# Hybrid block: latent attention, RWKV-style chunked recurrence, convolved gated feed-forward

A Trainium2 kernel in Tile, and a series of changes to it. Each change is traced through the code, then its result is given.

Dense weights stream through `wchunk` into `raw`, are split into `hi` and `lo` F32R tiles, and feed TensorE matmuls that accumulate in PSUM and are evacuated by ScalarE and VectorE. The eight recurrence blocks run as four pairs of `rw_pair` generators. A driver loop steps `old`, `cur` and `nxt` in that order on each pass, `nxt` unless it is held at HOLD or READY, both generators of a pair in the same step, and fills the gaps with `next(work, None)`. Pools give each tag a fixed number of slots, and a tile takes its slot at its first write, once all accesses to the slot's earlier tile are done. The framework inserts every semaphore from the recorded reads and writes.

## The inputs

The reference program's inputs, by name, type and shape:

~~~text
x: float32 [1, 256, 2048]
p: float32 [1, 1, 256, 256]
positions: int32 [1, 256]
pre_mix_norm: float32 [1, 2048]
w_in: float32 [1, 2048, 8544]
rw_mu: float32 [1, 3360]
rw_w0: float32 [1, 1024]
rw_w2: float32 [1, 64, 1024]
rw_a0: float32 [1, 1024]
rw_a2: float32 [1, 64, 1024]
rw_g2: float32 [1, 160, 1024]
rw_k_k: float32 [1, 1024]
rw_k_a: float32 [1, 1024]
rw_r_k: float32 [1, 16, 64]
rw_lnx_w: float32 [1, 1024]
rw_lnx_b: float32 [1, 1024]
mla_q_norm: float32 [1, 512]
mla_w_q_up: float32 [1, 512, 1536]
mla_kv_norm: float32 [1, 512]
mla_w_kv_up: float32 [1, 512, 2048]
w_branch_rw: float32 [1, 1024, 2048]
w_branch_mla: float32 [1, 1024, 2048]
w_out: float32 [1, 2048, 2048]
post_mix_norm: float32 [1, 2048]
pre_ffn_norm: float32 [1, 2048]
w_up: float32 [1, 2048, 11264]
conv_w: float32 [1, 3, 11264]
conv_b: float32 [1, 11264]
w_down: float32 [1, 5632, 2048]
post_ffn_norm: float32 [1, 2048]
w_ple: float32 [1, 256, 2048]
w_ple_gate: float32 [1, 2048, 2048]
ple_norm: float32 [1, 2048]
~~~

## The kernel

This version passes the check below. Parts that the changes do not touch are left out, as marked.

~~~python
from contextlib import ExitStack, nullcontext
from itertools import chain
import numpy as np
import concourse.bass as bass
import concourse.tile as tile
from concourse import mybir
F32 = mybir.dt.float32
F32R = mybir.dt.float32r
I32 = mybir.dt.int32
AF = mybir.ActivationFunctionType
ALU = mybir.AluOpType
AX = mybir.AxisListType
PSUM = bass.MemoryType.PSUM
P = 128
T = 256
D = 2048
KB = D // P
C = 64
NCH = T // C
NPAIR = 8
NFF = 44
WC = 1024
NH = 8
DS = float(np.exp(-0.5))
STEP, CHUNK, SUB = 2.4, 2.8, 1.56
NONE, READY, FREE, HOLD, AHEAD, TAIL = 0, 2, 3, 5, 6, 7
INV_FREQ = [1.0, 0.7498942017555237, 0.5623413324356079, 0.4216965138912201, 0.3162277638912201, 0.23713737726211548,
            0.17782793939113617, 0.1333521455526352, 0.10000000149011612, 0.0749894231557846, 0.05623413249850273,
            0.04216964915394783, 0.03162277489900589, 0.023713737726211548, 0.017782794311642647, 0.013335213996469975,
            0.009999999776482582, 0.007498942315578461, 0.005623413249850273, 0.0042169648222625256,
            0.003162277629598975, 0.0023713738191872835, 0.0017782794311642647, 0.0013335214462131262,
            0.0010000000474974513, 0.0007498941849917173, 0.000562341301701963, 0.0004216965171508491,
            0.0003162277571391314, 0.00023713737027719617, 0.00017782794020604342, 0.0001333521504420787]
_VEC = [("g_pre", 16), ("g_ffn", 16), ("mu", 27), ("w0", 8), ("a0", 8), ("k_k", 8), ("k_a", 8), ("r_k", 8),
        ("lnx_w", 8), ("lnx_b", 8), ("q_norm", 4), ("kv_norm", 4), ("cw0", 88), ("cw1", 88), ("cw2", 88), ("cb", 88)]
VO, _n = {}, 0
for _k, _w in _VEC:
    VO[_k] = _n
    _n += _w
NV = _n
_CST = [("ident", 128), ("bones", 128), ("gmask", 128), ("lm", 32), ("m16", 4), ("m32", 2), ("i16", 16),
        ("smask", 256), ("hsel", 2)]
_CSM = [("ones", 2), ("amask", 384), ("freq", 1)]
# ... lines 44 to 51 left out
NM = _n
def _consts():
    c, mc = np.zeros((128, NC_), np.float32), np.zeros((128, NM), np.float32)
    def put(k, a):
        d, o = (c, CO) if k in CO else (mc, MO)
        d[:, o[k]:o[k] + a.shape[1]] = a
    i = np.arange(128)
    put("ident", np.eye(128))
    blk = (i[:, None] // 64 == i[None, :] // 64)
    put("bones", blk * 1.0)
# ... lines 62 to 75 left out
    put("freq", np.tile(np.array(INV_FREQ, np.float32), 4)[:, None])
    return c, mc
_TWO_PI = 2.0 * np.pi
def _bits(v, n):
    m, e = np.frexp(v)
    return float(np.ldexp(np.floor(m * 2 ** n), e - n))
# ... lines 82 to 85 left out
MAGIC = 12582912.0
PIMAX = 3.1415925
def hybrid_block(tc, A):
# ... lines 89 to 95 left out
    cp = es.enter_context(tc.tile_pool(name="cp", bufs=1))
    cst = cp.tile([P, NC_], F32, name="cst")
    vec = cp.tile([P, NV], F32, name="vec")
    def V(k, i=0, n=1):
        return vec[:, VO[k] + i:VO[k] + i + n]
    def K(k, i=0, n=128):
        return cst[:, CO[k] + i:CO[k] + i + n]
    st = cp.tile([P, 64], F32, name="st")
    sp = es.enter_context(tc.tile_pool(name="sp", bufs=4))
    wp = es.enter_context(tc.tile_pool(name="wp", bufs=2))
    nch = [0]
    def wchunk(ap, k, keep=None):
        nch[0] += 1
        h, l = [], []
        with tc.high_priority(None if nch[0] > 8 else 0):
            raw = wp.tile([P, WC], F32, name="raw", bufs=3)
            nc.sync.dma_start(raw[:], ap)
            for c in range(0, WC, 512):
                if keep is None:
                    hi = wp.tile([P, 512], F32R, name="hi", bufs=5)
                    lo = wp.tile([P, 512], F32R, name="lo", bufs=5)
# ... lines 117 to 122 left out
        def cols(s):
            def at(i, c, n):
                c += i * (WC // k)
                return s[c // 512][:, c % 512:c % 512 + n]
            return at
        return cols(h), cols(l)
    def split(hi, lo, src):
        act(hi, src, AF.Copy)
        tt(out=lo, in0=src, in1=hi.bitcast(F32), op=ALU.subtract)
# ... lines 132 to 141 left out
    def fm3(ps, hi, lo, cols, mov, first, last):
        n, m = len(mov), len(cols)
        for i in range(n):
            for c, col in enumerate(cols):
                f, l = first and c == 0 and i == 0, last and c == m - 1 and i == n - 1
                mm(ps[:, c, :], hi(i, col, P), mov[i][:, 0:T], start=f, stop=False)
                mm(ps[:, c, :], hi(i, col, P), mov[i][:, T:2 * T], start=False, stop=False)
                mm(ps[:, c, :], lo(i, col, P), mov[i][:, 0:T], start=False, stop=l)
            yield 1
# ... lines 151 to 162 left out
    RA, RB = 1.681914091, 0.703952253
    def rsqrt(dst, v, w):
        t, p = w
        ts(out=dst.bitcast(I32), in0=v.bitcast(I32), scalar1=-0.5, scalar2=float(0x5F1FFFF9), op0=ALU.mult, op1=ALU.add)
        if dst.shape[1] == 1:
            ts(out=t, in0=dst, scalar1=dst, scalar2=v, op0=ALU.mult, op1=ALU.mult)
        else:
            tt(out=t, in0=dst, in1=dst, op=ALU.mult)
            tt(out=t, in0=t, in1=v, op=ALU.mult)
        stt(out=dst, in0=t, scalar=-RA / RB, in1=dst, op0=ALU.add, op1=ALU.mult)
        if dst.shape[1] == 1:
            ts(out=t, in0=dst, scalar1=dst, scalar2=v, op0=ALU.mult, op1=ALU.mult)
        else:
            tt(out=t, in0=dst, in1=dst, op=ALU.mult)
            tt(out=t, in0=t, in1=v, op=ALU.mult)
        ts(out=p, in0=t, scalar1=-0.375 * RB ** 5, scalar2=1.25 * RB ** 3, op0=ALU.mult, op1=ALU.add)
        tt(out=p, in0=p, in1=t, op=ALU.mult)
        stt(out=dst, in0=p, scalar=-1.875 * RB, in1=dst, op0=ALU.add, op1=ALU.mult)
    def rstd_col(dst, ss, n):
        v = sp.tile([P, 6], F32, name="rv")
        w = dst.shape[1]
        ts(out=v[:, 0:w], in0=ss, scalar1=1.0 / n, scalar2=1e-6, op0=ALU.mult, op1=ALU.add)
        rsqrt(dst, v[:, 0:w], (v[:, 2:2 + w], v[:, 4:4 + w]))
# ... lines 186 to 205 left out
    big = es.enter_context(tc.tile_pool(name="big", bufs=1))
    def act_tile(nm, o=0):
        t = big.tile([P, KB * 2 * T + 128], F32R, name=nm, tag="act")
        return [(t[:, x:x + T], t[:, x + T:x + 2 * T], t[:, x:x + 2 * T]) for x in range(o, o + KB * 2 * T, 2 * T)]
    def two(a, b):
        return bass.AP(a.tensor, a.offset, [a.ap[0], [b.offset - a.offset, 2], a.ap[1]])
    def row_tile(nm, s, shape=None, dt=F32):
        return big.tile(shape or [P, 2, D], dt, name=nm, tag=f"row{s}")
    def y_tile(nm):
        return row_tile(nm, 1, [P, 16 * T + 128], F32R)[:, 8:8 + 16 * T].rearrange("p (b t) -> p b t", b=8)
    uT = act_tile("uT", 8)
    psd = esp.enter_context(tc.tile_pool(name="psd", bufs=4, space=PSUM))
    pss = esp.enter_context(tc.tile_pool(name="pss", bufs=2, space=PSUM))
    nsm = [0]
    def small(nm, par=None):
        if par is None:
            par = nsm[0] % 2
            nsm[0] += 1
        return pss.tile([P, 512], F32, name=nm, tag=f"s{par}")
    xT = row_tile("xT", 0, [P, KB, T])
    def x_load(eng, kb, n):
        eng.dma_start(xT[:, kb:kb + n, :], A["xT"][kb // 4].rearrange("p (k t) -> p k t", k=4)[:, kb % 4:kb % 4 + n, :])
    def x_split(kb):
        g = V("g_pre", kb)
        act(uT[kb][0], xT[:, kb, :], AF.Copy, scale=g)
        stt(out=uT[kb][1], in0=xT[:, kb, :], scalar=g, in1=uT[kb][0].bitcast(F32),
            op0=ALU.mult, op1=ALU.subtract)
    def x_part(q):
        x_load(nc.sync, 4 * q, 4)
        for kb in range(4 * q, 4 * q + 4):
            x_split(kb)
    xn = row_tile("xn", 1)
    xr = A["x"].rearrange("(t p) d -> p t d", p=P)
    def stat_part(i):
        t, c = i // 2, slice(i % 2 * 1024, i % 2 * 1024 + 1024)
        x = xn[:, t, c]
        nc.sync.dma_start(x, xr[:, t, c])
        act(x, x, AF.Square, accum_out=st[:, i:i + 1])
    umov = [b[2] for b in uT]
    es_z = ExitStack()
    zp = es_z.enter_context(tc.tile_pool(name="zp", bufs=2, side="right"))
    es_e = ExitStack()
    mp = es_e.enter_context(tc.tile_pool(name="mp", bufs=1))
    mp.tile([P, 8], F32, name="off")
    def e1(nm, shape=None, dt=F32):
        return mp.tile(shape or [P, T], dt, name=nm, tag="e1", bufs=5)
    def e2(nm, shape=None, dt=F32):
        return mp.tile(shape or [P, 2 * T], dt, name=nm, tag="e2", bufs=17)
    def dense(mov, chunks, kc, ahead=None, cols=(0, P)):
        ps = psd.tile([P, 2, T], F32, name="d")
        n = len(chunks)
        for q, ap in enumerate(chunks):
            if ahead is not None:
                ahead(q)
            hi, lo = early.pop() if early else wchunk(ap, kc)
            yield from fm3(ps, hi, lo, cols, mov[kc * q:kc * q + kc], q == 0, q == n - 1)
        return ps
    def win_duo(i, ahead=None):
        return dense(umov, [A["w_in"][i, q] for q in range(4)], 4, ahead)
    def run(g):
        while True:
            try:
                next(g)
            except StopIteration as e:
                return e.value
    def weave(chains, work, units):
        due = 0.0
        while chains:
            chains = [g for g in chains if next(g, None) is not None]
            due += units
            while due >= 1.0:
                due -= 1.0
                next(work, None)
    def evac(out, ps, **k):
        with tc.high_priority():
            act(out, ps, AF.Copy, **k)
    def rw_mix(ps, i, dst, nb=2):
        with tc.high_priority():
            for c in range(nb):
                act(dst[:, c, :], ps[:, c, :], AF.Copy, scale=omu[:, i + c:i + c + 1])
                stt(out=dst[:, c, 1:T], in0=ps[:, c, 0:T - 1], scalar=V("mu", i + c), in1=dst[:, c, 1:T],
                    op0=ALU.mult, op1=ALU.add)
    def scaled(out, ps, nb=2):
        evac(out, ps)
        tt(out=out, in0=out, in1=rsb[:].unsqueeze(1).to_broadcast([P, nb, T]), op=ALU.mult)
    def bcast(col, dst):
        rb = e1("rb", [P, 2, P])
        for t in range(2):
            act(rb[:, t, :], col[:, t:t + 1].to_broadcast([P, P]), AF.Copy)
        rs = small("rs")
        for t in range(2):
            nc.tensor.transpose(rs[:, t * P:t * P + P], rb[:, t, :], ident)
        if dst is None:
            return rs[:, 0:T]
        act(dst, rs[:, 0:T], AF.Copy)
# ... lines 301 to 313 left out
    def latent_norm(z, pq, gain):
        s2 = sp.tile([P, 2], F32, name="s2")
        ss = sp.tile([P, 2], F32, name="ss")
# ... lines 317 to 334 left out
    raw = wp.tile([P, WC], F32, name="raw", bufs=3)
# ... lines 336 to 345 left out
    for c in range(2):
        x_split(c)
        hi = wp.tile([P, 512], F32R, name="hi", bufs=5)
        lo = wp.tile([P, 512], F32R, name="lo", bufs=5)
# ... lines 350 to 355 left out
    cm = mp.tile([P, NM], F32, name="cm")
    def KM(k, n=128, i=0):
        return cm[:, MO[k] + i:MO[k] + i + n]
    def first(q):
        if q:
            x_part(q)
    pos_i = e1("pos_i", dt=I32)
    def second(q):
        if q == 0:
            nc.sync.dma_start(cst[:, 0:P], A["cst"][:, 0:P])
        elif q == 1:
            nc.sync.dma_start(pos_i[:], A["positions"].partition_broadcast(P))
        elif q == 3:
            stat_part(0)
    def third(q):
        if q == 0:
            nc.sync.dma_start(cm[:], A["cm"])
        elif q % 2:
            stat_part(1 + q // 2)
    def fourth(q):
        if q == 0:
            nc.sync.dma_start(vec[:, KB:], A["vec"][:, KB:])
        elif q == 1:
            stat_part(3)
        elif q == 2:
            nc.sync.dma_start(cst[:, P:NC_], A["cst"][:, P:NC_])
# ... lines 382 to 396 left out
    cosT = mp.tile([P, T], F32, name="cosT")
    sinT = mp.tile([P, T], F32, name="sinT")
# ... lines 399 to 401 left out
    def reduce_by(dst, src, period, shift):
        nt = e1("nt")
        ts(out=nt[:], in0=src, scalar1=1.0 / (_TWO_PI * period), scalar2=shift, op0=ALU.mult, op1=ALU.add)
        ts(out=nt[:], in0=nt[:], scalar1=MAGIC, scalar2=None, op0=ALU.add)
        ts(out=nt[:], in0=nt[:], scalar1=MAGIC, scalar2=None, op0=ALU.subtract)
        for i, c in enumerate((PI1, PI2, PI3, PI4)):
            stt(out=dst, in0=nt[:], scalar=-c * period, in1=src if i == 0 else dst, op0=ALU.mult, op1=ALU.add)
# ... lines 409 to 418 left out
    hw0 = cp.tile([P, 8], F32, name="hw0")
    ha0 = cp.tile([P, 8], F32, name="ha0")
    oka = cp.tile([P, 8], F32, name="oka")
# ... lines 422 to 424 left out
    omu = cp.tile([P, 27], F32, name="omu")
# ... lines 426 to 431 left out
    LM = zp.tile([P, 7, T], F32R, name="LM", bufs=1)
    akv = latent(lat[2:4])
    ps = run(dense(umov, [A["w_in1"][q] for q in range(2)], 8, cols=(0,)))
    rsb = mp.tile([P, T], F32, name="rsb")
# ... lines 436 to 448 left out
    zz = [[zp.tile([P, 2, T], F32, name="z0")], [], [], []]
# ... lines 450 to 464 left out
    Q = [slice(32 * i, 32 * i + 32) for i in range(4)]
    for i in (0, 2):
        ts(out=sinT[Q[i]], in0=sinT[Q[i]], scalar1=-1.0, scalar2=None, op0=ALU.mult)
    kpe = [mp.tile([P, T], F32, name=f"kpe{i}") for i in range(2)]
# ... lines 469 to 478 left out
    def up2(ap, lat):
        ps = yield from dense(lat, [ap], 4)
        o = e2("upo", [P, 2, T])
        evac(o[:], ps[:])
        return o
    def u_part(q):
        for kb in range(4 * q, 4 * q + 4):
            stt(out=xT[:, kb, :], in0=xT[:, kb, :], scalar=V("g_pre", kb), in1=rsb[:], op0=ALU.mult, op1=ALU.mult)
        for kb in range(4 * q, 4 * q + 4, 2):
            split(*(two(uT[kb][x], uT[kb + 1][x]) for x in range(2)), xT[:, kb:kb + 2, :])
    qp = []
    for j in range(2):
# ... lines 491 to 495 left out
        a = mp.tile([P, 2, T], F32, name=f"qp{j}")
# ... lines 497 to 501 left out
    for g in range(2):
        pv = [[psd.tile([P, 512], F32, name=f"dv{t}", tag="d")] for t in range(2)]
# ... lines 504 to 510 left out
    SC = float(192.0 ** -0.5)
    mix = row_tile("mix", 0, [P, KB, T])
    ymla = y_tile("ymla")
    def attention(h, q, k):
        pr = []
        for qi in range(2):
# ... lines 517 to 523 left out
            m = mp.tile([P, 4], F32, name="m", bufs=4)
# ... lines 525 to 546 left out
    def rw_in(q, zz, blocks=range(3)):
        for b in blocks:
            ps = yield from win_duo(5 + 3 * q + b)
            z = zp.tile([P, 2, T], F32, name=f"z{b}")
            rw_mix(ps, 3 + 8 * b + 2 * q, z[:])
            zz.append(z)
    rw0 = chain(rw_in(0, zz[0], (1, 2)), rw_in(1, zz[1], (0,)))
    qk = []
    def qk_up(g):
        q = yield from up2(A["w_q"][g], cq)
        k = yield from up2(A["w_kv"][g], ckv)
        qk.append((q, k))
    run(qk_up(0))
    for g in range(4):
        def work(g=g):
            if g < 3:
                yield from qk_up(g + 1)
            for _ in range(12):
                next(rw0, None)
                yield 1
# ... lines 567 to 571 left out
    def branch_mla(j):
        pb = yield from dense(ym, [A["w_bm"][j, q] for q in range(2)], 4)
        evac(mix[:, 2 * j:2 * j + 2, :], pb[:], scale=0.5)
# ... lines 575 to 577 left out
    ep = es_e.enter_context(tc.tile_pool(name="ep", bufs=1))
    Xbs, krs = [[ep.tile([P, NCH, 2, C], F32, name=f"{nm}{i}") for i in range(2)] for nm in ("Xb", "kb")]
    for n in Xbs + krs:
        nc.gpsimd.memset(n[:], 0.0)
    rp16 = ep.tile([P, 16, 2 * NCH * 16], F32, name="rp16")
    nc.gpsimd.memset(rp16[:, 15, :], 1.0)
    def bc(ap, n):
        return ap.unsqueeze(1).to_broadcast([P, n, P])
    def rw_pair(J, j, k, r, v):
        par = j % 2
        def e1(nm, shape=None, dt=F32):
            return ep.tile(shape or [P, T], dt, name=nm, tag=f"e1{par}", bufs=7)
        def e2(nm, shape=None, dt=F32):
            return ep.tile(shape or [P, 2 * T], dt, name=nm, tag=f"e2{par}", bufs=3)
        def small(nm):
            return pss.tile([P, 512], F32, name=nm, tag=f"s{par}")
        c4 = lambda ap: ap.rearrange("p (c n) -> p c n", c=NCH)
        heads = ((0, slice(0, 64)), (1, slice(64, 128)))
        lwr = ep.tile([P, 4, P], F32, name="lwr", tag="lwr", bufs=2)
        nc.scalar.dma_start(lwr[:], A["w_lora"][j].rearrange("p (a n) -> p a n", a=4))
        yield NONE, STEP
        lws = ep.tile([P, 2, P], F32R, name="lws", tag="lws", bufs=2)
# ... lines 600 to 602 left out
        yield NONE, STEP
        pwa = small("pw")
        pw, pa = pwa[:, 0:T], pwa[:, T:2 * T]
        for x, o in enumerate((pw, pa)):
            mm(o, lws[:, x, :], LM[:, x, :], start=x == 0, stop=False)
            mm(o, lws[:, x, :], LM[:, 2 + 4 * x, :], start=False, stop=x == 1)
        yield NONE, STEP
        cs = e1("cs")
        ld = e1("ld")
        act(ld[:], pw, AF.Tanh, bias=hw0[:, j:j + 1], scale=0.5)
        act(ld[:], ld[:], AF.Copy, scale=-0.5 * DS, bias=-0.5 * DS)
        nc.vector.tensor_tensor_scan(cs[:], K("smask", 0, T), ld[:], 0.0, ALU.mult, ALU.add)
        yield NONE, STEP
        a = e1("a")
        act(a[:], pa, AF.Tanh, bias=ha0[:, j:j + 1], scale=0.5)
        act(a[:], a[:], AF.Copy, scale=0.5, bias=0.5)
        yield NONE, STEP
        pp = ep.tile([P, NCH, C + 1], F32, name=f"pp{par}", bufs=2)
        nc.gpsimd.memset(pp[:, :, 0:1], 1.0)
        act(pp[:, :, 1:C + 1], c4(cs[:]), AF.Exp)
        pin = e1("pin")
        act(pin[:], cs[:], AF.Exp, scale=-1.0)
        yield NONE, STEP
        kk = e1("kk")
        act(kk[:], k, AF.Copy, scale=V("k_k", j))
        yield NONE, STEP
        sq = e1("sq1")
        act(sq[:], kk[:], AF.Square)
        yield NONE, STEP
        pq = small("pq")
        for t in range(2):
            mm(pq[:, 2 * t:2 * t + 2], sq[:, t * P:t * P + P], K("hsel", 0, 2), start=t == 0, stop=t == 1)
        yield NONE, STEP
        if par == 0:
            J["nv"] = sp.tile([P, 4, 2, 4], F32, name="nv")
        nv = J["nv"]
        ts(out=nv[:, 0, par, :], in0=pq[:, 0:4], scalar1=1e-24, scalar2=None, op0=ALU.max)
        if par == 1:
            nvs = [nv[:, i].rearrange("p r n -> p (r n)") for i in range(4)]
            rsqrt(nvs[1], nvs[0], nvs[2:])
        yield NONE, STEP
        rb = e1("rb", [P, 4, C])
        act(rb[:], nv[:, 1, par, :].unsqueeze(2).to_broadcast([P, 4, C]), AF.Copy)
        yield NONE, STEP
        nr = small("nr")
        for t in range(2):
            nc.tensor.transpose(nr[:, t * P:t * P + P], rb[:, 2 * t:2 * t + 2, :].rearrange("p h n -> p (h n)"), ident)
        yield NONE, STEP
        tt(out=kk[:], in0=kk[:], in1=nr[:, 0:T], op=ALU.mult)
        yield NONE, STEP
        yield HOLD, STEP
        bk = ep.tile([P, NCH, 3 * C], F32, name=f"bk{par}", bufs=1)
        kr = ep.tile([P, NCH, P], F32, name=f"kr{par}", bufs=1)
        tt(out=kr[:, :, 0:C], in0=c4(kk[:]), in1=pp[:, :, 0:C], op=ALU.mult)
        tt(out=kr[:, :, C:P], in0=c4(r), in1=pp[:, :, 1:C + 1], op=ALU.mult)
        yield NONE, STEP
        be = e1("be")
        tt(out=be[:], in0=kk[:], in1=a[:], op=ALU.mult)
        tt(out=bk[:, :, 0:C], in0=c4(be[:]), in1=c4(pin[:]), op=ALU.mult)
        act(a[:], a[:], AF.Identity, scale=V("k_a", j), bias=oka[:, j:j + 1])
        yield NONE, STEP
        kp = e1("kp")
        tt(out=kp[:], in0=k, in1=a[:], op=ALU.mult)
        tt(out=bk[:, :, C:2 * C], in0=c4(kp[:]), in1=c4(pin[:]), op=ALU.mult)
        nc.gpsimd.tensor_copy(bk[64:128, :, 2 * C:3 * C], bk[64:128, :, 0:C])
        yield NONE, STEP
        rk = e1("rk")
        stt(out=rk[:], in0=r, scalar=V("r_k", j), in1=kp[:], op0=ALU.mult, op1=ALU.mult)
        for _ in range(3):
            yield NONE, STEP
        pr = small("pr")
        mm(pr[:, 0:T], K("bones"), rk[:], start=True, stop=True)
        bo = e1("bo")
        tt(out=bo[:], in0=v, in1=pr[:, 0:T], op=ALU.mult)
        yield READY, STEP
        gm = ep.tile([P, NCH, 2, 2, C], F32, name=f"gm{par}", bufs=1)
        n = ep.tile([P, NCH, C], F32, name=f"n{par}", bufs=1)
        kb, Xb = krs[par], Xbs[par]
        yield NONE, STEP
        pgs = [small(f"pg{h}") for h in range(2)]
        for c in range(NCH):
            for h in range(2):
                hs = slice(64 * h, 64 * h + 64)
                mm(pgs[h][:, c * P:c * P + P], bk[hs, c, h * C:h * C + 2 * C], kr[hs, c, :], start=True, stop=True)
        for h in range(2):
            hs = slice(64 * h, 64 * h + 64)
            tt(out=gm[:, :, :, h, :], in0=pgs[h][:].rearrange("p (c a n) -> p c a n", c=NCH, a=2),
               in1=K("gmask").rearrange("p (a n) -> p a n", a=2).unsqueeze(1).to_broadcast([P, NCH, 2, C]), op=ALU.mult)
            act(n[hs], gm[hs, :, 0, h, :], AF.Copy)
            act(gm[hs, :, 0, h, :], kr[hs, :, 0:C], AF.Copy)
            nc.gpsimd.tensor_copy(kb[hs, :, h, :], kr[hs, :, C:P])
        yield NONE, STEP
        vw = e2("vw", [P, NCH, 2, C])
        for h, hs in heads:
            nc.gpsimd.memset(vw[hs, :, h, :], 0.0)
            nc.gpsimd.tensor_copy(vw[hs, :, 1 - h, :], c4(v)[hs])
        dm = e1("dm", [P, NCH, C])
        b4 = lambda ap: ap.rearrange("p c (b j) -> p c b j", j=16)
        m16 = K("m16", 0, 4).unsqueeze(1).unsqueeze(3).to_broadcast([P, NCH, 4, 16])
        tt(out=b4(dm[:]), in0=b4(n[:]), in1=m16, op=ALU.mult)
        if par == 0:
            J["dg"] = ep.tile([P, 2, NCH, 16], F32, name="dg", tag="dg", bufs=1)
            J["xc"] = ep.tile([P, 2, NCH, 16], F32, name="xc", bufs=1)
        dg, xc = J["dg"], J["xc"]
        nc.vector.tensor_reduce(out=dg[:, par], in_=dm[:].rearrange("p c (b j) -> p c j b", j=16), axis=AX.X, op=ALU.add)
        yield NONE, STEP
        i16 = K("i16", 0, 16).unsqueeze(1).to_broadcast([P, 2 * NCH, 16])
# ... lines 710 to 714 left out
        for o in range(0, 15, 3):
            if par == 1:
                for i in range(o, o + 3):
                    nc.vector.stream_shuffle(out=rp16[:, i, :], in_=dg[:].rearrange("p r c j -> p (r c j)"),
                                             mask=[i] * 16 + [16 + i] * 16)
            yield NONE, SUB
        for t in range(1, 16):
            if par == 1:
                pd = ep.tile([P, 2 * NCH, 16], F32, name="pd", tag="dg", bufs=1)
                r8 = rp16[:].rearrange("p i (q j) -> p q i j", j=16)
                tt(out=pd[:, :, 0:t + 1], in0=x8[:, :, 0:t + 1], in1=r8[:, :, 0:t + 1, t], op=ALU.mult)
                nc.vector.tensor_reduce(out=x8[:, :, t], in_=pd[:, :, 0:t + 1], axis=AX.X, op=ALU.add)
            yield NONE, SUB
        lgs = ep.tile([P, 3, P], F32R, name="lgs", bufs=2)
        act(lgs[:, 0:2, :], lwr[:, 2:4, :], AF.Copy)
        tt(out=lgs[:, 2, :], in0=lwr[:, 2, :], in1=lgs[:, 0, :].bitcast(F32), op=ALU.subtract)
        tt(out=lgs[32:64, 1, :], in0=lwr[32:64, 3, :], in1=lgs[32:64, 1, :].bitcast(F32), op=ALU.subtract)
        xc = xc[:, par]
        Xc = ep.tile([P, NCH, 32], F32, name=f"Xc{par}", bufs=1)
        tt(out=Xc[:].rearrange("p c (b j) -> p c b j", j=16), in0=xc.unsqueeze(2).to_broadcast([P, NCH, 2, 16]),
# ... lines 735 to 737 left out
        Q = [slice(32 * i, 32 * i + 32) for i in range(4)]
        def each(nm, tiles, lhsT, rhs):
            ps = small(nm)
            for c in range(NCH):
                for i, o in tiles:
                    mm(ps[Q[o], 32 * c:32 * c + 32], lhsT(i, c), rhs[Q[i], c, :], start=True, stop=True)
            return ps[:, 0:P].rearrange("p (c n) -> p c n", c=NCH)
        YH = e1("YH")
        Y, H = [YH[:, P * i:P * i + P].rearrange("p (c n) -> p c n", c=NCH) for i in range(2)]
        own = [(i, i) for i in range(4)]
        nc.vector.transpose(out=Y, in_=Xc[:])
        yield AHEAD, STEP
        ph = each("ph", own, lambda i, c: n[Q[i], c, i % 2 * 32:i % 2 * 32 + 32], Y)
        with tc.high_priority():
# ... lines 752 to 754 left out
        with tc.high_priority():
            tt(out=Xc[:], in0=Xc[:], in1=px, op=ALU.subtract)
            nc.vector.transpose(out=Y, in_=Xc[:])
        for i in range(4):
            nc.gpsimd.tensor_copy(Xb[Q[i], :, i // 2, i % 2 * 32:i % 2 * 32 + 32], Xc[Q[i]])
        yield NONE, STEP
        ph = each("ph", [(0, 1), (2, 3)], lambda i, c: n[Q[i], c, 32:64], Y)
        with tc.high_priority():
            act(H[Q[1]], ph[Q[1]], AF.Copy)
            nc.vector.tensor_copy(H[Q[3]], ph[Q[3]])
        yield NONE, STEP
        px = each("px", [(1, 0), (3, 2)], lambda i, c: H[Q[i], c, :], Xc)
        act(Xb[Q[0], :, 0, 32:64], px[Q[0]], AF.Copy, scale=-1.0)
        ts(out=Xb[Q[2], :, 1, 32:64], in0=px[Q[2]], scalar1=-1.0, scalar2=None, op0=ALU.mult)
        yield NONE, STEP
        bt = e2("bt", [P, NCH, 2, C])
        for h in range(2):
            hs = slice(64 * h, 64 * h + 64)
            pb = small("pb")
            for c in range(NCH):
                nc.tensor.transpose(pb[:, c * C:c * C + C], bk[hs, c, h * C:h * C + 2 * C], ident[hs, hs])
            o = pb[:, 0:T].rearrange("p (c n) -> p c n", c=NCH)
            act(bt[:, :, h, :], o, AF.Copy) if h == 0 else nc.vector.tensor_copy(bt[:, :, h, :], o)
        yield FREE, STEP
        sv = e2("sv", [P, NCH, 2, C])
        av = e2("av", [P, NCH, 2, C])
        pv = small("pv")
        two = lambda ap: ap.rearrange("p h n -> p (h n)")
        for c in range(NCH):
            nc.tensor.transpose(pv[:, c * P:c * P + P], two(vw[:, c]), ident)
        with tc.high_priority():
            act(sv[:].rearrange("p c h n -> p (c h n)"), pv[:], AF.Copy)
        nc.gpsimd.tensor_copy(av[:], sv[:])
        R = ep.tile([P, C], F32, name=f"R{par}", bufs=1)
        lo_, hi_ = slice(0, 64), slice(64, 128)
        yield NONE, STEP
        for c in range(NCH):
            yield NONE, CHUNK
            pc = small("pc")
            b = lambda i: pc[:, i * P:i * P + P]
            o = lambda i, h, hs: pc[hs, i * P + h * C:i * P + h * C + C]
            mm(b(0), two(gm[:, c, 0]), two(sv[:, c]), start=True, stop=True)
            act(R[lo_, :], o(0, 0, lo_), AF.Copy)
            act(R[hi_, :], o(0, 1, hi_), AF.Copy)
            yield NONE, CHUNK
            mm(pc[:, P:P + C], two(Xb[:, c]), R[:], start=True, stop=True)
            act(av[lo_, c, 0, :], o(1, 0, lo_), AF.Copy, scale=-1.0)
            act(av[hi_, c, 1, :], o(1, 0, hi_), AF.Copy, scale=-1.0)
            if c < NCH - 1:
                pC = pp[:, c, C:C + 1]
                s0 = ep.tile([P, 2, C], F32, name=f"s0{par}", bufs=1)
                act(two(s0[:]), two(sv[:, c]), AF.Copy, scale=pC)
            yield NONE, CHUNK
            if c < NCH - 1:
                mm(b(2), two(bt[:, c]), two(av[:, c]), start=True, stop=True)
                for h, hs in heads:
                    stt(out=sv[hs, c + 1, h, :], in0=o(2, h, hs), scalar=pC[hs], in1=s0[hs, h, :],
                        op0=ALU.mult, op1=ALU.add)
        y = e1("y", [P, NCH, C])
        py = small("yc")
        for c in range(NCH):
            for lt, rt in ((kb[:, c], sv), (gm[:, c, 1], av))[c == 0:]:
                for h, hs in heads:
                    mm(py[hs, c * C:c * C + C], lt[:, h, :], rt[:, c, h, :], start=rt is sv or c == 0, stop=rt is av)
        act(y[:], cc(py), AF.Copy)
        yield TAIL, STEP
        if par == 0:
            J["gs"] = sp.tile([P, 5, 2, NCH], F32, name="gs")
        gs = J["gs"][:, :, par]
        bc4 = lambda ap: ap.unsqueeze(2).to_broadcast([P, NCH, C])
        nc.vector.tensor_reduce(out=gs[:, 0, :], in_=y[:], axis=AX.X, op=ALU.add)
        ts(out=gs[:, 0, :], in0=gs[:, 0, :], scalar1=1.0 / C, scalar2=None, op0=ALU.mult)
        tt(out=y[:], in0=y[:], in1=bc4(gs[:, 0, :]), op=ALU.subtract)
        yield NONE, STEP
        sq = e1("sq1", [P, NCH, C])
        act(sq[:], y[:], AF.Square)
        nc.vector.tensor_reduce(out=gs[:, 1, :], in_=sq[:], axis=AX.X, op=ALU.add)
        ts(out=gs[:, 1, :], in0=gs[:, 1, :], scalar1=1.0 / C, scalar2=64e-5, op0=ALU.mult, op1=ALU.add)
        yield NONE, STEP
        if par == 1:
            g8 = [J["gs"][:, i].rearrange("p r n -> p (r n)") for i in range(5)]
            rsqrt(g8[2], g8[1], g8[3:])
        for _ in range(3):
            yield NONE, STEP
        tt(out=y[:], in0=y[:], in1=bc4(gs[:, 2, :]), op=ALU.mult)
        yield NONE, STEP
        yield NONE, STEP
        pm = small("pm")
        for c in range(NCH):
            for hs in (lo_, hi_):
                mm(pm[hs, c * C:c * C + C], y[hs, c, :], ident[hs, hs], start=c == 0, stop=c == NCH - 1)
        y = e1("yf")
        act(y[:], pm[:, 0:T], AF.Identity, scale=V("lnx_w", j), bias=V("lnx_b", j))
        yield NONE, STEP
        tt(out=y[:], in0=y[:], in1=bo[:], op=ALU.add)
        yield NONE, STEP
        pg = small("pgt")
        mm(pg[:, 0:T], lgs[:, 0, :], LM[:, 3, :], start=True, stop=False)
        mm(pg[:, 0:T], lgs[:, 0, :], LM[:, 4, :], start=False, stop=False)
        mm(pg[:, 0:T], lgs[:, 2, :], LM[:, 3, :], start=False, stop=False)
        mm(pg[:, 0:T], lgs[0:96, 1, :], LM[0:96, 5, :], start=False, stop=True)
        tt(out=y[:], in0=y[:], in1=pg[:, 0:T], op=ALU.mult)
        split(yrw[:, j, 0:T], yrw[:, j, T:2 * T], y[:])
    def gate(i, tag="zt"):
        g = zp.tile([P, 2, T], F32, name="g", tag=tag)
        ps = yield from win_duo(i)
        with tc.high_priority():
            act(g[:], ps[:], AF.Tanh, scale=0.5)
        return g
    def gate_mla(j):
        g = yield from gate(25 + j)
        m = mix[:, 2 * j:2 * j + 2, :]
        stt(out=m, in0=g[:], scalar=1.0, in1=m, op0=ALU.add, op1=ALU.mult)
    grw = []
    TAGS = ["z0", "z1", "z2"] * 2 + ["zt"] * 2
    def dense_work():
# ... lines 871 to 881 left out
        for j in range(8):
            g = yield from gate(17 + j, TAGS[j])
            act(g[:], g[:], AF.Copy, scale=0.5, bias=0.5)
            grw.append(g)
    work = dense_work()
    def duo(q):
        while len(zz[q]) < 3:
            next(work)
        J = {}
        return [rw_pair(J, 2 * q + c, *[z[:, c, :] for z in zz[q]]) for c in range(2)]
    due = 0.0
    cur, nxt, old, mark, free, q = duo(0), [], [], 0, False, 0
    while cur or old:
        if old:
            m = [next(g, None) for g in old][0]
            if m is None:
                old = []
        if cur:
            m = [next(g, None) for g in cur][0]
            if m[0] == AHEAD and q < 3:
                q += 1
                nxt, mark = duo(q), 0
            free = free or m[0] == FREE
            if m[0] == TAIL:
                assert not old
                old, cur = cur, []
        if nxt and mark != READY and (mark != HOLD or free):
            mark = [next(g, None) for g in nxt][0][0]
        if nxt and mark == READY and not cur:
            cur, nxt, free = nxt, [], False
        due += m[1] if m else STEP
        while due >= 1.0:
            due -= 1.0
            next(work, None)
    run(work)
    es_e.close()
    es_t = ExitStack()
    pe = es_t.enter_context(tc.tile_pool(name="pe", bufs=1))
    e = pe.tile([P, 2, D], F32, name="e")
    pS = pe.tile([P, 2, 2 * T], F32R, name="pS")
    pf = e[:, 0, 0:2 * T].rearrange("p (k t) -> p k t", k=2)
    nc.scalar.dma_start(pf, A["pT"].rearrange("(k p) t -> p k t", p=P))
    split(pS[:, :, 0:T], pS[:, :, T:2 * T], pf)
    es_m = ExitStack()
    gtp = es_m.enter_context(tc.tile_pool(name="gtp", bufs=2))
    mixs = es_m.enter_context(tc.tile_pool(name="mxp", bufs=1)).tile([P, KB, 2 * T], F32R, name="mixs")
    yr = [yrw[:, b, :] for b in range(8)]
    for j in range(8):
        g = grw[j]
        pb = run(dense(yr, [A["w_br"][j, q] for q in range(2)], 4))
        d = slice(2 * j, 2 * j + 2)
        t3 = gtp.tile([P, 2, T], F32, name="g3")
# ... lines 934 to 936 left out
        def mixed(t3=t3, d=d):
            split(mixs[:, d, 0:T], mixs[:, d, T:2 * T], t3[:])
        if j < 7:
            mixed()
# ... lines 941 to 943 left out
    def queued(ins):
        return nullcontext() if ins is None else tc.issue_after(ins.ins)
    def tm_all(pool, w, stat, done, late=0, keep=None, side=(), after=None):
        side = list(side)
        n = w.shape[0] // 2
        q = 0
        for gs, kc in (((0, 1), 1), ((2,), 2), ((3,), 2)):
            ps = [[pool.tile([P, 512], F32, name=f"e{t}" if g == 2 else f"o{t}{g % 3}") for g in gs] for t in range(2)]
            held = []
            for k in range(0, n, kc):
                own = gs == (3,) and k >= n - late
                if side:
                    side.pop(0)()
                with queued(after[q] if after and q < 2 else None):
                    hi, lo = wchunk(w[q], kc, (lambda c, k=k: keep(k - n + late + c)) if own and keep else None)
                q += 1
                a = (ps, hi, lo, [stat(k + c) for c in range(kc)], k == 0, k + kc == n)
# ... lines 961 to 963 left out
            for t in range(2):
                if t == 1:
                    for a in held:
                        tm(*a, (1,))
                for g, b in zip(gs, ps[t]):
                    done(t, g, b)
    def load(dst, src):
        return lambda: nc.sync.dma_start(dst, src)
    def gain_bc(pool, ap, name="gbc"):
        g = pool.tile([P, D], F32, name=name)
        return g, [load(g[:, c:c + 1024], ap[c:c + 1024].partition_broadcast(P)) for c in range(0, D, 1024)]
    def col4(c0):
        return st[:, c0:c0 + 8].rearrange("p (t g) -> p t g", t=2)
    def post(gb, mg, gbc, c0):
        late = []
        def done(t, g, b):
            junk = gb.tile([P, 512], F32, name="junk", bufs=2)
# ... lines 981 to 983 left out
                def gained():
                    tt(out=mg[:, t, cs_], in0=b[:], in1=gbc[:, cs_], op=ALU.mult)
# ... lines 986 to 994 left out
    def rstd4(r, c0):
        nc.vector.tensor_reduce(out=r, in_=col4(c0), axis=AX.X, op=ALU.add)
        rstd_col(r, r, D)
    def post_rows(h, mg, c0, dst, gain):
        r = st[:, c0 + 8:c0 + 10]
        for g in range(4):
            cs_ = slice(g * 512, g * 512 + 512)
            for t in range(2):
                i = stt(out=h[:, t, cs_], in0=mg[:, t, cs_], scalar=r[:, t:t + 1], in1=h[:, t, cs_], op0=ALU.mult, op1=ALU.add)
                if g == 0:
                    rows = i
            a, v = to_fm(lambda nm: trp.tile([P, 512], F32, name=nm), dst, h, gain, (4 * g, 4 * g + 4))
# ... lines 1007 to 1009 left out
    trp = es_t.enter_context(tc.tile_pool(name="trp", bufs=2, space=PSUM))
    def embed(pool, gs):
        for g in gs:
            hi, lo = wchunk(A["w_ple"][g], 2)
            ps = [[pool.tile([P, 512], F32, name=f"e{t}")] for t in range(2)]
            tm(ps, hi, lo, [pS[:, 0, :], pS[:, 1, :]], True, True)
            for t in range(2):
                act(e[:, t, g * 512:g * 512 + 512], ps[t][0][:], AF.Copy, scale=0.5)
    h = row_tile("h", 0)
    xr2 = A["x"].rearrange("(t p) d -> p t d", p=P)
# ... lines 1020 to 1022 left out
    with tc.tile_pool(name="gb", bufs=1) as gb, tc.tile_pool(name="pso", bufs=1, space=PSUM, reuse_waits="tile") as pso:
        gbc, gl = gain_bc(gb, A["g_pm"])
        for t in range(2):
            pso.tile([P, 512], F32, name=f"e{t}")
        tm_all(pso, A["w_out"], lambda kb: mixs[:, kb, :], post(gb, mg, gbc, 8), side=SIDE0[:1] + [mixed] + SIDE0[2:] + gl + late_x)
        rows = post_rows(h, mg, 8, u2, "g_ffn")
        embed(pso, (0, 1))
    es_m.close()
    es_f = ExitStack()
    fp = es_f.enter_context(tc.tile_pool(name="fp", bufs=1))
    f = fp.tile([P, NFF, T], F32, name="f")
    es_g = ExitStack()
    es_g.enter_context(tc.tile_pool(name="pad", bufs=1, side="right")).tile([P, 72], F32, name="pad")
    fsp = es_g.enter_context(tc.tile_pool(name="fs", bufs=4, side="right"))
    gb = es_g.enter_context(tc.tile_pool(name="gb2", bufs=1, side="right"))
    with tc.tile_pool(name="fw", bufs=2) as fw, tc.tile_pool(name="psu", bufs=3, space=PSUM, reuse_waits="tile") as psu:
        u2m = u2
        zc = [fp.tile([P, 2, T + 2], F32, name=f"zc{i}") for i in range(2)]
        for z in zc:
            nc.gpsimd.memset(z[:, :, 0:2], 0.0)
        def conv_sum(j, ps):
            z = zc[j % 2]
            y = fw.tile([P, 2, T], F32, name="cy")
            with tc.high_priority():
                act(y[:], ps[:, :, 0:T], AF.Copy)
                tt(out=z[:, :, 2:T + 2], in0=ps[:, :, T:2 * T], in1=y[:], op=ALU.add)
        def conv(j):
            z = zc[j % 2]
            y = fw.tile([P, 2, T], F32, name="cy")
            tt(out=z[:, :, 2:T + 2], in0=z[:, :, 2:T + 2], in1=u2s[:].unsqueeze(1).to_broadcast([P, 2, T]), op=ALU.mult)
            for c in range(2):
                m = j + NFF * c
                act(y[:, c, :], z[:, c, 2:T + 2], AF.Identity, bias=V("cb", m), scale=V("cw2", m))
                stt(out=y[:, c, :], in0=z[:, c, 1:T + 1], scalar=V("cw1", m), in1=y[:, c, :], op0=ALU.mult, op1=ALU.add)
                stt(out=y[:, c, :], in0=z[:, c, 0:T], scalar=V("cw0", m), in1=y[:, c, :], op0=ALU.mult, op1=ALU.add)
            act(y[:, 0, :], y[:, 0, :], AF.Gelu_apprx_tanh)
            tt(out=f[:, j, :], in0=y[:, 0, :], in1=y[:, 1, :], op=ALU.mult)
        highs = row_tile("highs", 1, [P, 16 * T + 128], F32R)[:, 8:8 + 16 * T].rearrange("p (b n) -> p b n", b=8)
        pu, parts = {}, []
        for n, (j, q) in enumerate([(j, q) for q in range(4) for j in range(3)] + [(j, q) for j in range(3, NFF) for q in range(4)]):
            if q == 0:
                pu[j] = psu.tile([P, 2, 512], F32, name="d")
            ps = pu[j]
            with queued(rows[n] if n < 2 else None):
                keep = None if j < 3 else lambda c: (highs[:, 2 * q + c, :],
                                                     wp.tile([P, 512], F32R, name=("hi", "lo")[c], bufs=5))
                parts.append((*wchunk(A["w_up"][j, q], 4, keep), u2m[4 * q:4 * q + 4]))
            if j < 3 or q == 3:
                fm(ps, parts, [0, P], j > 2 or q == 0, q == 3)
                parts = []
            if j < 2 and q == 3:
                conv_sum(j, ps)
            if (j, q) == (0, 3):
                with queued(rows[2]):
                    for t in range(2):
                        for g in range(4):
                            junk = gb.tile([P, 512], F32, name="junk", bufs=2)
# ... lines 1080 to 1082 left out
            if (j, q) == (3, 0):
                rbr = fp.tile([P, 2, P], F32, name="rbr")
                for t in range(2):
                    act(rbr[:, t, :], r[:, t:t + 1].to_broadcast([P, P]), AF.Copy)
                prb = trp.tile([P, 512], F32, name="tr")
                for t in range(2):
                    nc.tensor.transpose(prb[:, t * P:t * P + P], rbr[:, t, :], ident)
                u2s = fp.tile([P, T], F32, name="u2s")
                act(u2s[:], prb[:, 0:T], AF.Copy)
# ... lines 1092 to 1100 left out
    with tc.tile_pool(name="psw", bufs=1, space=PSUM, reuse_waits="tile") as psw:
        gbc, gl = gain_bc(gb, A["g_pf"])
        gple, gl2 = gain_bc(gb, A["g_pl"], "gple")
        def f_split(kb):
            s = fsp.tile([P, 2 * T], F32R, name="fsplit")
            split(s[:, 0:T], s[:, T:2 * T], f[:, kb, :])
            return s
# ... lines 1108 to 1111 left out
        def gated(t, g, b):
# ... lines 1113 to 1117 left out
            th = gb.tile([P, 512], F32, name="th", tag="junk", bufs=2)
            junk = gb.tile([P, 512], F32, name="junk", bufs=2)
# ... lines 1120 to 1141 left out
        lp = es_f.enter_context(tc.tile_pool(name="late", bufs=1, reuse_waits="tile"))
        late = lp.tile([P, 10, 2, 512], F32R, name="late")
        eg = lp.tile([P, 512], F32, name="eg")
# ... lines 1145 to 1150 left out
def _layout(I):
    A = {}
# ... lines 1153 to 1160 left out
    def cols(k, a):
        a = np.asarray(a).reshape(-1, P).T
        vec[:, VO[k]:VO[k] + a.shape[1]] = a
# ... lines 1164 to 1176 left out
    def stat(w, blocks, kc):
        kb = w.shape[0] // P
        out = np.empty((len(blocks), kb // kc, P, kc, 2, P), np.float32)
        wr = w.reshape(kb // kc, kc, P, w.shape[1])
        for i, b in enumerate(blocks):
            for c in range(2):
                out[i, :, :, :, c, :] = wr[:, :, :, b[c]:b[c] + P].transpose(0, 2, 1, 3)
        return out.reshape(len(blocks), kb // kc, P, kc * 2 * P)
# ... lines 1185 to 1198 left out
    for j in range(8):
        c = slice(j * P, j * P + P)
        wl[j, :, 0], wl[j, :, 1] = np.tile(w2[:, c], (2, 1)), np.tile(a2[:, c], (2, 1))
        wl[j, :, 2], wl[j, 0:96, 3] = g2[0:128, c], np.tile(g2[128:160, c], (3, 1))
# ... lines 1203 to 1214 left out
    def mov(w):
        r = w.reshape(-1, P, D)
        q = w.reshape(-1, 2, P, D)
        return np.concatenate([r[:, :, 0:1024]] + [q[:, :, :, c:c + 512].transpose(0, 2, 1, 3).reshape(-1, P, 1024)
                                                  for c in (1024, 1536)], 0)
# ... lines 1220 to 1224 left out
def kernel(**inputs):
# ... lines 1226 to 1229 left out
    A = {k: nc.dram_tensor(f"in_{k}", a.shape, mybir.dt.from_np(a.dtype), kind="ExternalInput").ap()
         for k, a in arrays.items()}
    A["out"] = nc.dram_tensor("out_0", (T, D), F32, kind="ExternalOutput").ap()
# ... lines 1233 to 1237 left out
~~~

## The check

Each version is built for the chip and then run in the instruction-level simulator with its race detector on. The run must end, and the outputs must be finite and agree with the reference within bounds. A version can fail by a data race (a PSUM bank conflict among them), a semaphore race, a deadlock, NaN or inf, wrong values, a read of memory that it has not written, or a refusal by the build. The simulator fills memory that was never written with NaN and refuses most reads of bytes that still belong to an earlier tile. Tile gives a tile its slot at its first write; tiles of one tag take their slots in the order in which the code first writes them, while other ready work may be reordered; a deadlock over slots is found when the kernel is built.

## Change 1, to the kernel above

~~~diff
--- before.py
+++ after.py
@@ -23,7 +23,7 @@
 NH = 8
 DS = float(np.exp(-0.5))
 STEP, CHUNK, SUB = 2.4, 2.8, 1.56
-NONE, READY, FREE, HOLD, AHEAD, TAIL = 0, 2, 3, 5, 6, 7
+NONE, READY, FREE, HOLD, AHEAD, TAIL, CHUNKS, REST = 0, 2, 3, 5, 6, 7, 8, 9
 INV_FREQ = [1.0, 0.7498942017555237, 0.5623413324356079, 0.4216965138912201, 0.3162277638912201, 0.23713737726211548,
             0.17782793939113617, 0.1333521455526352, 0.10000000149011612, 0.0749894231557846, 0.05623413249850273,
             0.04216964915394783, 0.03162277489900589, 0.023713737726211548, 0.017782794311642647, 0.013335213996469975,
@@ -834,8 +834,9 @@
         if par == 1:
             g8 = [J["gs"][:, i].rearrange("p r n -> p (r n)") for i in range(5)]
             rsqrt(g8[2], g8[1], g8[3:])
-        for _ in range(3):
-            yield NONE, STEP
+        yield NONE, STEP
+        yield NONE, STEP
+        yield REST, STEP
         tt(out=y[:], in0=y[:], in1=bc4(gs[:, 2, :]), op=ALU.mult)
         yield NONE, STEP
         yield NONE, STEP
@@ -891,13 +892,16 @@
         return [rw_pair(J, 2 * q + c, *[z[:, c, :] for z in zz[q]]) for c in range(2)]
     due = 0.0
     cur, nxt, old, mark, free, q = duo(0), [], [], 0, False, 0
+    rest = chunks = False
     while cur or old:
-        if old:
+        if old and not (rest and cur and not chunks):
             m = [next(g, None) for g in old][0]
+            rest = m is not None and m[0] == REST
             if m is None:
                 old = []
         if cur:
             m = [next(g, None) for g in cur][0]
+            chunks = chunks or m[0] == AHEAD
             if m[0] == AHEAD and q < 3:
                 q += 1
                 nxt, mark = duo(q), 0
@@ -908,7 +912,7 @@
         if nxt and mark != READY and (mark != HOLD or free):
             mark = [next(g, None) for g in nxt][0][0]
         if nxt and mark == READY and not cur:
-            cur, nxt, free = nxt, [], False
+            cur, nxt, free, chunks = nxt, [], False, False
         due += m[1] if m else STEP
         while due >= 1.0:
             due -= 1.0
~~~

The change adds a REST yield to rw_pair and makes the driver loop pause the old pair there until the current pair reaches AHEAD. Two things are to be checked: whether the two lgs slots can serve the current pair's writes given where the old pair's pgt matmuls now stand, and whether the e1{par} tiles still get slots, without a cycle of waits, in the new write order.

A pair writes two `lgs` tiles, one per `par`, so `bufs=2` holds one pair. Their last reader, `mm(pg[:, 0:T], lgs[0:96, 1, :], LM[0:96, 5, :], start=False, stop=True)`, now stands behind REST. The old pair resumes only after AHEAD, and the current pair writes `lgs` before AHEAD. Those writes wait for readers that come later in the code.

The readers cannot move ahead. The waiting `lgs` write still has to read `lwr`, so both `lwr` slots stay held. The next pair, created at AHEAD, needs one for its DMA, and its `lws` carries `w_lora` blocks, which the printed code loads only into `lwr`. Its `pw` stands two passes after AHEAD, the old pair's `pgt` five. Both have tag `s{par}`, first written in code order. So `pgt` waits for `pw`, `pw` for `lwr`, `lwr` for `lgs`, and `lgs` for `pgt`.

In `e1{par}`, the old pair's `bo` and the current pair's `bo` and `YH` are live when `yf` is written. With `yf` that makes 4 of 7 slots, so `yf` adds no wait on later code. The circle through `lgs` is a deadlock.

Verdict: it deadlocks.

Result: the version deadlocked.

~~~text
DeadlockException: Deadlock detected!
Tile lgs_4983 (needed by I-4984, InstActivation from kernel.py::729) is waiting for a slot of tag 'lgs' (without tag= or offset=, a tile's tag is its name) of pool 'ep' (bufs=2); all of that tag's slots are held by lgs_3553, lgs_3559.
Tile lwr_5027 (needed by I-5028, InstDMACopy from kernel.py::597) is waiting for a slot of tag 'lwr' (without tag= or offset=, a tile's tag is its name) of pool 'ep' (bufs=2); all of that tag's slots are held by lwr_3581, lwr_3583.
Tile h_9524 (needed by I-9720, InstDMACopy from kernel.py::975) is waiting for a slot of tag 'row0' of pool 'big' (bufs=1); all of that tag's slots are held by mix_1509.
[cut]
~~~

## Change 2, to the kernel above

~~~diff
--- before.py
+++ after.py
@@ -819,7 +819,7 @@
         act(y[:], cc(py), AF.Copy)
         yield TAIL, STEP
         if par == 0:
-            J["gs"] = sp.tile([P, 5, 2, NCH], F32, name="gs")
+            J["gs"] = sp.tile([P, 5, 2, NCH], F32, name="gs", bufs=2)
         gs = J["gs"][:, :, par]
         bc4 = lambda ap: ap.unsqueeze(2).to_broadcast([P, NCH, C])
         nc.vector.tensor_reduce(out=gs[:, 0, :], in_=y[:], axis=AX.X, op=ALU.add)
~~~

The change gives the gs tile in pool sp two buffers in place of the pool's default of four. Two things are to be checked: whether no more than two gs tiles are in use at once, from the first reduce to the multiply by gs[:, 2, :], and whether every pool placed after the smaller sp still has a valid address range against earlier tiles.

A pair makes one `gs` tile, in its `par == 0` generator, on the first step after `yield TAIL, STEP`. The driver meets TAIL with `assert not old`, so both generators of the preceding pair have ended by then. Their last access, `tt(out=y[:], in0=y[:], in1=bc4(gs[:, 2, :]), op=ALU.mult)`, therefore stands earlier in the code than the next pair's first reduce. In code order one `gs` is in use at a time. There are four pairs, and the third takes the first one's slot, whose readers all lie behind it. That wait points backwards only and closes no circle.

One `gs` holds 5·2·4 floats, 160 bytes per partition, so two slots fewer shrink `sp` by 320 bytes. Left-side pools opened later start 320 bytes lower, while `side="right"` pools keep their place, so the free room between them grows. 320 is a multiple of 4, which keeps fp32 operands element-aligned, as the Trainium skill's SBUF page requires. Where a later pool covers bytes of a closed one, its first writes wait for accesses that precede them in the code.

Verdict: it passes the check.

Result: the version passed the check.

## Change 3, to the kernel above

~~~diff
--- before.py
+++ after.py
@@ -634,7 +634,7 @@
             mm(pq[:, 2 * t:2 * t + 2], sq[:, t * P:t * P + P], K("hsel", 0, 2), start=t == 0, stop=t == 1)
         yield NONE, STEP
         if par == 0:
-            J["nv"] = sp.tile([P, 4, 2, 4], F32, name="nv")
+            J["nv"] = sp.tile([P, 4, 2, 4], F32, name="nv", bufs=2)
         nv = J["nv"]
         ts(out=nv[:, 0, par, :], in0=pq[:, 0:4], scalar1=1e-24, scalar2=None, op0=ALU.max)
         if par == 1:
~~~

The change gives the nv tile in pool sp two buffers in place of the pool's default of four. Two things are to be checked: whether the rb copies of both generators of a pair have read nv before its slot is written for a later pair, and whether the tiles placed after the smaller sp still have valid addresses against earlier tiles.

One `nv` tile serves a pair through `J["nv"]`. In one driver step `par` 0 writes `nv[:, 0, 0, :]`, then `par` 1 writes `nv[:, 0, 1, :]` and runs `rsqrt(nvs[1], nvs[0], nvs[2:])`. In the next step both generators issue `act(rb[:], nv[:, 1, par, :].unsqueeze(2).to_broadcast([P, 4, C]), AF.Copy)`, the last access. The next pair is created by `nxt, mark = duo(q), 0` only when this pair yields AHEAD, after 15 passes of `for t in range(1, 16):`. So both `rb` copies stand in the code before any later pair's `nv` is written. The third of four `nv` tiles reuses the first one's slot and waits only on earlier code.

An `nv` holds 4·2·4 floats, 128 bytes per partition, so `sp` loses 256 bytes. Left-side pools opened afterwards move down by 256 bytes and right-side pools stay, so pools open together cannot come to overlap. 256 is a multiple of 4, and fp32 starts stay aligned. After `es_e.close()` and `es_m.close()`, tiles placed on reused bytes wait for accesses that the code issues before them, so no wait points forward.

Verdict: it passes the check.

Result: the version passed the check.

## Change 4, to the kernel above

~~~diff
--- before.py
+++ after.py
@@ -837,16 +837,16 @@
         for _ in range(3):
             yield NONE, STEP
         tt(out=y[:], in0=y[:], in1=bc4(gs[:, 2, :]), op=ALU.mult)
-        yield NONE, STEP
-        yield NONE, STEP
-        pm = small("pm")
-        for c in range(NCH):
-            for hs in (lo_, hi_):
-                mm(pm[hs, c * C:c * C + C], y[hs, c, :], ident[hs, hs], start=c == 0, stop=c == NCH - 1)
-        y = e1("yf")
-        act(y[:], pm[:, 0:T], AF.Identity, scale=V("lnx_w", j), bias=V("lnx_b", j))
-        yield NONE, STEP
-        tt(out=y[:], in0=y[:], in1=bo[:], op=ALU.add)
+        yt, yf = [e1(nm, [P, NCH, 2, 32]) for nm in ("yt", "yf")]
+        for t in (yt, yf):
+            nc.vector.transpose(out=t[:].rearrange("p c b n -> p (c b n)"), in_=y[:].rearrange("p c n -> p (c n)"))
+        yield NONE, STEP
+        for i in range(4):
+            act(yf[Q[i ^ 1], :, i % 2, :], yt[Q[i], :, 1 - i % 2, :], AF.Copy)
+        yield NONE, STEP
+        yield NONE, STEP
+        y = yf[:].rearrange("p c b n -> p (c b n)")
+        stt(out=y, in0=y, scalar=V("lnx_w", j), in1=bo[:], op0=ALU.mult, op1=ALU.add)
         yield NONE, STEP
         pg = small("pgt")
         mm(pg[:, 0:T], lgs[:, 0, :], LM[:, 3, :], start=True, stop=False)
~~~

The change replaces the pm matmul transpose and the affine steps after it with two vector transposes, four quadrant copies and one stt. Two things are to be checked: whether yf holds each head's full 64x64 transpose per chunk after the Q copies, and whether the value multiplied by pg equals the normalized y times lnx_w plus lnx_b plus bo.

VectorE's transpose works on 32x32 blocks, as the Trainium skill's VectorE page says. After it, `yt[Q[i], c, b, :]` holds channels 32b to 32b+31 of head i//2 on its partitions, and tokens of half i%2 along its columns. A full 64x64 transpose needs this block on quadrant 2(i//2)+b, column half i%2. For b = i%2 that is its own place, which the second transpose has already filled in `yf`. For b = 1-i%2 it is quadrant i^1, and `act(yf[Q[i ^ 1], :, i % 2, :], yt[Q[i], :, 1 - i % 2, :], AF.Copy)` puts it there. The four copies complete both heads.

The removed line `act(y[:], pm[:, 0:T], AF.Identity, scale=V("lnx_w", j), bias=V("lnx_b", j))` gave y·lnx_w + lnx_b, and the `tt` after it added `bo`. The new `stt` takes the scalar `V("lnx_w", j)` with `ALU.mult`, then adds `bo[:]`. No printed line now reads `lnx_b`, and `tt(out=y[:], in0=y[:], in1=pg[:, 0:T], op=ALU.mult)` still only multiplies. `yrw` receives (y·lnx_w + bo)·pg, short by lnx_b·pg in every channel, and that error passes through `w_br` into the output.

Verdict: it gives wrong values.

Result: the version gave wrong values.

~~~text
output 0 (1, 256, 2048): relative error 3.399e-02 (under 2e-2 is asked for); farthest at (0, 30, 1864): -24.311201095581055 for -59.450714111328125
~~~
